# A change to a kernel

A Trainium2 kernel in Tile. Each change is traced through the code before it is run; then its result is given, and at the end why.

## The inputs

From the reference program:

~~~python
D_MODEL = 1024
BATCH = 1
SEQ = 1024
DEPTH = 1
CHUNK = 64
N_META = 16
Q_BLOCK = 128
N_PAD = Q_BLOCK - N_META
PREFIX = N_PAD + N_META
MIX_WIDTH = D_MODEL
RET_HEADS = 4
RET_DV = (MIX_WIDTH // 2) // RET_HEADS
RET_DK = RET_DV // 2
FOX_HEADS = 8
FOX_DH = (MIX_WIDTH // 2) // FOX_HEADS
D_FF = 2816
CONV_W = 3
ROPE_BASE = 10000.0
EPS = 1e-6
NEG = -1e30
RET_QK = RET_HEADS * RET_DK
RET_V = RET_HEADS * RET_DV
FOX_W = FOX_HEADS * FOX_DH
SPLIT_POINTS = (RET_QK, 2 * RET_QK, 2 * RET_QK + RET_V, 2 * RET_QK + 2 * RET_V,
                2 * RET_QK + 2 * RET_V + FOX_W, 2 * RET_QK + 2 * RET_V + 2 * FOX_W,
                2 * RET_QK + 2 * RET_V + 3 * FOX_W)
IN_WIDTH = 2 * RET_QK + 2 * RET_V + 3 * FOX_W + FOX_HEADS
kernel_name = "hymba_retention_fox_convffn_block"
_drawn_inputs = setup_inputs
def setup_inputs(seed: int = 0) -> dict:
    key = jax.random.key(seed)
    ks = jax.random.split(key, 13)
    f32 = jnp.float32
    return {
        "x": jax.random.normal(ks[0], (BATCH, SEQ, D_MODEL), f32),
        "meta_tokens": jax.random.normal(ks[1], (N_META, D_MODEL), f32),
        "attn_norm_g": 1.0 + 0.02 * jax.random.normal(ks[2], (DEPTH, D_MODEL), f32),
        "w_in": jax.random.normal(ks[3], (DEPTH, D_MODEL, IN_WIDTH), f32) * D_MODEL ** -0.5,
        "fox_forget_b": jax.random.uniform(ks[4], (DEPTH, FOX_HEADS), f32, 1.0, 5.0),
        "ret_norm_g": 1.0 + 0.02 * jax.random.normal(ks[5], (DEPTH, RET_V), f32),
        "w_out": jax.random.normal(ks[6], (DEPTH, MIX_WIDTH, D_MODEL), f32) * MIX_WIDTH ** -0.5,
        "ffn_norm_g": 1.0 + 0.02 * jax.random.normal(ks[7], (DEPTH, D_MODEL), f32),
        "w_up": jax.random.normal(ks[8], (DEPTH, D_MODEL, 2 * D_FF), f32) * D_MODEL ** -0.5,
        "conv_w": jax.random.normal(ks[9], (DEPTH, CONV_W, D_FF), f32) * CONV_W ** -0.5,
        "conv_b": 0.02 * jax.random.normal(ks[10], (DEPTH, D_FF), f32),
        "w_down": jax.random.normal(ks[11], (DEPTH, D_FF, D_MODEL), f32) * D_FF ** -0.5,
        "final_norm_g": 1.0 + 0.02 * jax.random.normal(ks[12], (D_MODEL,), f32),
    }
def setup_inputs(seed=0):
    import zlib
    import numpy as np
    out = dict(_drawn_inputs(seed))
    spreads = {}
    factors = {'attn_norm_g': 2.919,
     'ret_norm_g': 6.514,
     'ffn_norm_g': 4.136,
     'conv_b': 6.086,
     'final_norm_g': 2.891}
    for name, (base, spread) in spreads.items():
        noise = np.random.default_rng([zlib.crc32(name.encode()), seed]).standard_normal(out[name].shape)
        drawn = base * np.exp(spread * noise) if base else spread * noise
        out[name] = __import__('jax').numpy.asarray(drawn.astype(out[name].dtype))
    for name, factor in factors.items():
        out[name] = (out[name] * factor).astype(out[name].dtype)
    return out
~~~

## The kernel

This version passes the check below. Parts that the changes do not touch are left out, as marked.

~~~python
from contextlib import ExitStack, nullcontext
import numpy as np
import concourse.bass as bass
import concourse.tile as tile
from concourse import mybir
from concourse.bass import bass_isa
from concourse._compat import with_exitstack
F32 = mybir.dt.float32
F32R = mybir.dt.float32r
AF = mybir.ActivationFunctionType
ALU = mybir.AluOpType
PSUM = bass.MemoryType.PSUM
DRAM = bass.MemoryType.DRAM
P = 128
NM = 16
NF = 1024
NT = NM + NF
Q0 = 14
NQ = NT - Q0
KT = 8
NH_R = 4
NH_F = 8
NFT = 22
EPS = 1e-6
NEG = -1e30
CH_T = [(0, 346), (346, 348), (694, 346)]
CH_Q = [(0, 342), (342, 342), (684, 342)]
TT = [(0, NM)] + [(NM + P * j, P) for j in range(8)]
KTILES = [(P * j, min(P, NT - P * j)) for j in range(9)]
S_AG, S_FG, S_LG, S_RG = 0, 8, 16, 24
S_CW, S_CB, S_FB, S_END = 28, 94, 116, 124
FX = {}
# ... lines 33 to 41 left out
CHUNKS = [(14, 242), (256, 256), (512, 256), (768, 272)]
CW = 272
XG = [0, NM + 256, NM+512, NM+768, NT]
# ... lines 45 to 51 left out
RV = 3
# ... lines 53 to 57 left out
RB = 2
# ... lines 59 to 71 left out
SUME = [255, 0, 0]
OUTE = [127, 8, 66]
@with_exitstack
def tile_hymba_block(ctx, tc, xt, wrv0, wrv1, wft, wout, wup, wdn, small, cst, rope, dtab, out):
    nc = tc.nc
    act, dve, pool, pe, sp = nc.scalar, nc.vector, nc.gpsimd, nc.tensor, nc.sync
    def f(t):
        return t.bitcast(F32)
    def mk(es, name, bufs=1, **kw):
        return es.enter_context(tc.tile_pool(name=name, bufs=bufs, reuse_waits="tile", **kw))
    cp = mk(ctx, "const")
    dr = ctx.enter_context(tc.tile_pool(name="dram", bufs=1, space=DRAM))
    eps_ = ExitStack()
    pj = mk(eps_, "psj", 3, space=PSUM)
    pq = mk(eps_, "psq", 3, space=PSUM)
    pv = mk(eps_, "psv", 2, space=PSUM)
    names = {id(pj): "psj", id(pq): "psq", id(pv): "psv"}
    mix_d = [dr.tile([P, NQ], F32, name=f"mix{k}") for k in range(KT)]
    def bank(pl):
        n = names[id(pl)]
        return pl.tile([P, 512], F32, tag=n, name=n)
    sm = cp.tile([P, S_END], F32, name="sm")
    idf = cp.tile([P, P], F32, name="idf")
# ... lines 95 to 106 stand in the diff
    def rstd(d, n, src, scale, pl):
        pc, fc = (104, 10) if n == NT else (114, 9)
        ps = bank(pl)
        for c in range(fc):
            pe.matmul(ps[:pc, c:c + 1], lhsT=src[:, c::fc], rhs=ones, start=True, stop=True)
        r = cp.tile([P, 10], F32, tag="rst", name="rst", bufs=2)
        act.activation(r[:pc, :fc], ps[:pc, :fc], AF.Sqrt, bias=epsc[:pc], scale=scale)
        dve.reciprocal(r[:pc, :fc], r[:pc, :fc])
        sp.dma_start(d.rearrange("o (p c) -> (o p) c", c=fc), r[:pc, :fc])
    sp_ = mk(ctx, "st", 2)
    wa = ExitStack()
    xp = mk(wa, "xp")
    xh = xp.tile([P, KT, NT], F32R, name="xh")
    xl = xp.tile([P, KT, NT], F32R, name="xl")
    rb = xp.tile([P, NT], F32, name="rb")
    wf = mk(wa, "wf", 2)
    wge = ExitStack()
    wg = mk(wge, "wg", 2)
    def stage(nm, dt=F32):
        return sp_.tile([P, NT], dt, tag="st", name=nm)
    def load_ft(name, eng_lo, after=None):
        off = FX[name]
        hs, ls = [], []
        for half in range(2):
            raw = wf.tile([P, 520], F32, tag="raw", name="f_raw", bufs=RB)[:, :512]
            with tc.issue_after(after.ins) if after is not None else nullcontext():
                sp.dma_start(raw, wft[:, off + half * 512:off + (half + 1) * 512])
            h = wg.tile([P, 4, P], F32R, tag="fh", name="f_hi")
            l = wg.tile([P, 4, P], F32R, tag="fl", name="f_lo")
            split(h, l, raw.rearrange("p (a b) -> p a b", b=P), eng_lo)
            hs.append(h)
            ls.append(l)
        return hs, ls
    def proj_t(unit, chunks, t0):
        hs, ls = unit
        pss = [bank(pj) for _ in chunks]
        for k in range(KT):
            w_h, w_l = hs[k // 4][:, k % 4, :], ls[k // 4][:, k % 4, :]
# ... lines 145 to 149 left out
    def proj_n(wt, k, ps, t0, c0, w):
        w_h, w_l = wt[k]
# ... lines 152 to 155 left out
    def load_rv(p, wr, pool_, k):
        w = RVW[p]
        raw = pool_.tile([P, 520], F32, tag="raw", name="rv_raw", bufs=RV)
        sp.dma_start(raw[:, :w], (wrv0, wrv1)[p][:, k * w:(k + 1) * w])
        h = wr.tile([P, 520], F32R, tag="rh", name="rv_hi", bufs=8)
        l = wr.tile([P, 520], F32R, tag="rl", name="rv_lo", bufs=8)
        split(h[:, :w], l[:, :w], raw[:, :w], (dve if RVE == "dve" or (RVE == "mix" and k % 2) else pool) if p == 0 else (dve, pool)[W1[k]])
        return h, l
    def forget_gates(bb, z):
        n = 9 * NH_F
        zf = z.rearrange("p a b -> p (a b)")
        t1, t2, t3, t4 = [bb.tile([P, n], F32, tag=f"fg{i}", name=f"fg{i}") for i in range(4)]
        dve.scalar_tensor_tensor(t1, zf, -1.0, zf, op0=ALU.mult, op1=ALU.max)
        act.activation(t1, t1, AF.Exp, scale=-1.0)
        dve.tensor_scalar(t2, t1, 1.0, None, op0=ALU.add)
        dve.tensor_scalar(t3, t2, -1.0, None, op0=ALU.add)
        dve.tensor_scalar(t4, t3, 0.0, None, op0=ALU.is_equal)
        act.activation(t2, t2, AF.Ln)
        dve.tensor_tensor(t2, t2, t4, op=ALU.add)
        dve.tensor_tensor(t3, t3, t4, op=ALU.add)
        dve.reciprocal(t3, t3)
        dve.tensor_tensor(t1, t1, t3, op=ALU.mult)
        dve.tensor_tensor(t1, t1, t2, op=ALU.mult)
        dve.tensor_scalar(t2, zf, 0.0, None, op0=ALU.min)
        dve.tensor_tensor(t2, t2, t1, op=ALU.subtract)
        tri = bb.tile([P, 2 * P], F32, tag="tri", name="tri")
        sp.dma_start(tri, cst[:, P:3 * P])
        ps = bank(pq)
        pe.matmul(ps[:, :n], lhsT=tri[:, :P], rhs=t2, start=True, stop=True)
        pe.matmul(ps[:, n:2 * n], lhsT=tri[:, P:], rhs=t2, start=True, stop=True)
        cs = bb.tile([P, n], F32, tag="fg3", name="cs")
        cp_ = bb.tile([P, n], F32, tag="fg1", name="cp")
        dve.tensor_scalar(cs, ps[:, :n], -1.0, None, op0=ALU.mult)
        dve.tensor_copy(cp_, ps[:, n:2 * n])
        for j in range(1, 8):
            c = slice(NH_F * j, NH_F * (j + 1))
# ... lines 192 to 201 stand in the diff
        dts = []
        for s in range(2):
            dt = bk.tile([P, 514], F32, tag="dt", name="dt", bufs=2)
            sp.dma_start(dt, dtab[2 * p + s])
            dts.append(dt)
        rss = [bb.tile([P, P], F32, tag="rs", name="rs", bufs=2) for _ in range(2)]
        r2s = [None, None]
        if p == 0:
            z = bk.tile([P, 9, NH_F], F32, tag="z", name="z")
            pool.memset(z, 200.0)
        ev = [0]
        for b in range(4):
            T0 = NM + 256 * b
            js = ([0] if b == 0 else []) + [2 * b + 1, 2 * b + 2]
            g0, g1 = TT[js[0]][0], T0 + 256
            qs = Q0 if b == 0 else T0
            nq_ = g1 - qs
            nqs, nks, vns = {}, {}, {}
            rj = rts[max(i for i in range(len(rts)) if XT[i] <= js[-1])]
            for j in js:
                t0, r = TT[j]
                tb = bk.tile([P, 384], F32, tag="ropet", name="ropet", bufs=3)
                sp.dma_start(tb[:r], rope[p, :r, j * 384:(j + 1) * 384])
                if ps_first is not None and b == 0:
                    ps = ps_first[0][j]
                else:
                    ps = bank(pj)
                    for k in range(KT):
                        proj_n(wt, k, ps, t0, 0, rw)
                y = bk.tile([P, 4, 2, 32], F32, tag="ry", name="ry", bufs=2)
                act.activation(y[:r].rearrange("p a b c -> p (a b c)"), ps[:r, :256], AF.Copy, scale=rj[:r, j:j + 1])
# ... lines 233 to 254 left out
            for nm in ("ka", "qa", "ql", "kb", "qb"):
                ops[nm] = bk.tile([P, CW], F32R, tag=nm, name=nm, bufs=2)
                def src(j, r):
# ... lines 258 to 261 left out
                for j in js:
                    t0, r = TT[j]
# ... lines 264 to 269 left out
            for j in js:
                t0, r = TT[j]
# ... lines 272 to 284 left out
            for s in range(2):
                h = 2 * p + s
                k2, q2, ql = ops["ka" if s == 0 else "kb"], ops["qa" if s == 0 else "qb"], ops["ql"]
# ... lines 288 to 290 left out
                for (j, q_) in keys:
                    t0, r = TT[j]
# ... lines 293 to 305 left out
                po = bank(pv)
# ... lines 307 to 312 left out
                for i, (j, q_) in enumerate(keys):
                    r = TT[j][1]
                    n = g1 - q_
                    o_ = po[:, q_ - qs:nq_]
# ... lines 317 to 321 left out
                if b < 3:
# ... lines 323 to 328 left out
                    R = rss[s]
                    tmp = bb.tile([P, P], F32, tag="rtmp", name="rtmp", bufs=1)
# ... lines 331 to 344 left out
        def fin():
            for s in range(2):
# ... lines 347 to 349 left out
                if RP[p]:
                    rs_ = bb.tile([P, NQ], F32, tag="rss", name="rss")
                    pool.partition_all_reduce(rs_, sq, P, bass_isa.ReduceOp.add)
                    sp.dma_start(ro_d[h], rs_[0:1, :])
                    r = cp.tile([P, 10], F32, tag="rst", name="rst", bufs=2)
                    ro2 = ro_d[h].rearrange("o (p c) -> (o p) c", c=9)
                    sp.dma_start(r[:114, :9], ro2)
                    act.activation(r[:114, :9], r[:114, :9], AF.Sqrt, bias=epsc[:114], scale=1.0 / P)
                    dve.reciprocal(r[:114, :9], r[:114, :9])
                    sp.dma_start(ro2, r[:114, :9])
                else:
                    rstd(ro_d[h], NQ, sq, 1.0 / P, pv)
                if p == 1:
                    sp.dma_start(mix_d[h], ots[s])
            if p == 0:
                forget_gates(bb, z)
        return fin, ots
    eg = ExitStack()
    gp = mk(eg, "gp", 2, side="right")
    ra = ExitStack()
    wr = mk(ra, "wr")
    bk = mk(ra, "bk")
    sp.dma_start(sm, small)
    pool.memset(ones, 1.0)
    pool.memset(epsc, EPS)
    warm = cp.tile([P, 1], F32, name="warm")
    act.activation(warm, ones, AF.Sqrt)
    xs_ = ExitStack()
    xsp = mk(xs_, "xsp", 3)
    acc = stage("acc")
    XW = max(b - a for a, b in zip(XG, XG[1:]))
    lx = []
    wt0 = []
    zt = xsp.tile([P, 640], F32R, name="zt")
# ... lines 384 to 390 stand in the diff
        c0, c1 = XG[gi], XG[gi + 1]
        n = c1 - c0
        xs = xsp.tile([P, XW], F32, tag="xs", name="xs", bufs=XB)[:, :n]
        lx.append(sp.dma_start(xs, xt[:, k * NT + c0:k * NT + c1]))
        if gi == 0:
            wt0.append(load_rv(0, wr, xsp, k))
        g = sm[:, S_AG + k:S_AG + k + 1]
        act.activation(xh[:, k, c0:c1], xs, AF.Copy, scale=g)
        dve.scalar_tensor_tensor(xl[:, k, c0:c1], xs, g, f(xh)[:, k, c0:c1], op0=ALU.mult, op1=ALU.subtract)
        if k == 0:
            act.activation(acc[:, c0:c1], xs, AF.Square)
        else:
            sq = xsp.tile([P, XW], F32, tag="sqx", name="sq", bufs=2)[:, :n]
            if XS[gi] == 0:
                dve.tensor_tensor(sq, xs, xs, op=ALU.mult)
            elif XS[gi] == 1:
                pool.tensor_tensor(sq, xs, xs, op=ALU.mult)
            else:
                act.activation(sq, xs, AF.Square)
            (dve if XAD[gi] == 0 else pool).tensor_tensor(acc[:, c0:c1], acc[:, c0:c1], sq, op=ALU.add)
    def rt_cols(tiles, dst, c0):
        ps = bank(pv)
        for i, (t0, r) in enumerate(tiles):
            m = min(P, NT - t0)
            pe.matmul(ps[:m, i:i + 1], lhsT=acc[:, t0:t0 + m], rhs=ones, start=True, stop=True)
        n = len(tiles)
        parts = [(P, 0, n)] if tiles[-1][0] + P <= NT else [(P, 0, n - 1), (tiles[-1][1], n - 1, n)]
        for m, i, e in parts:
            r_ = dst[:m, c0 + i:c0 + e]
            act.activation(r_, ps[:m, i:e], AF.Sqrt, bias=epsc[:m], scale=1.0 / 1024)
            dve.reciprocal(r_, r_)
    for k in range(KT):
        load_x(k, 0)
        if k == KT - 1:
            rt_cols(TT[:3], rts[0], 0)
        for j in range(3):
            proj_n(wt0, k, ps_first[0][j], TT[j][0], 0, 264)
        for j in range(3):
            proj_n(wt0, k, ps_first[1][j], TT[j][0], 264, 256)
    for gi in range(1, len(rts)):
        for k in range(KT):
            load_x(k, gi)
        rt_cols(TT[XT[gi]:XT[gi + 1]], rts[gi], XT[gi])
    sp.dma_start(idf, cst[:, 0:P])
    dve.tensor_copy(idr, idf)
    ro_d = [dr.tile([1, NQ], F32, name=f"ro{h}") for h in range(4)]
    def norms():
        for i, r in enumerate(rts):
            dve.tensor_copy(r9[:, XT[i]:XT[i + 1]], r[:, XT[i]:XT[i + 1]])
        rb_d = dr.tile([1, NT], F32, name="rb_d")
        ps = bank(pv)
        pe.transpose(ps[:9, :P], r9, idf)
        act.copy(rT, ps[:9, :P])
# ... lines 444 to 455 stand in the diff
    mixg_d = [dr.tile([P, NQ], F32, name=f"mixg{h}") for h in range(7)]
    def gate(h, gt, o, late=False):
        for ps, (a, n) in zip(proj_t(load_ft(f"rg{h}", (dve, pool)[GL[h]], lx[-1] if h == 0 else None), CH_Q, Q0), CH_Q):
            dve.tensor_tensor(gt[:, a:a + n], ps[:, :n], rb[:, Q0 + a:Q0 + a + n], op=ALU.mult)
        act.activation(gt, gt, AF.Silu)
        if late:
            sp.dma_start(o, ro_d[h].to_broadcast([P, NQ]))
            dve.tensor_tensor(gt, gt, o, op=ALU.mult)
            sp.dma_start(o, mix_d[h])
        dve.scalar_tensor_tensor(gt, gt, sm[:, S_RG + h:S_RG + h + 1], o, op0=ALU.mult, op1=ALU.mult)
        sp.dma_start(mixg_d[h] if late else mix_d[h], gt)
    def scale_rows(k):
        raw, rc = stage("sraw")[:, :NQ], stage("src")[:, :NQ]
        sp.dma_start(raw, mix_d[k])
        sp.dma_start(rc, ro_d[k].to_broadcast([P, NQ]))
        dve.tensor_tensor(raw, raw, rc, op=ALU.mult)
        sp.dma_start(mixg_d[k], raw)
    gate(0, stage("gate")[:, :NQ], ots[0])
# ... lines 474 to 520 stand in the diff
            raws[u] = []
            for hf in range(2):
                raw = wf.tile([P, 520], F32, tag="raw", name="f_raw", bufs=RB)[:, :512]
                sp.dma_start(raw, wft[:, off + hf * 512:off + (hf + 1) * 512])
                raws[u].append(raw)
    def w_split(u):
        if u < len(units_w):
            wts[u] = []
            for raw in raws.pop(u):
                h = wg.tile([P, 4, P], F32R, tag="fh", name="f_hi")
# ... lines 531 to 771 stand in the diff
                ma = mk(so, "ma")
# ... lines 773 to 798 stand in the diff
    pj = mk(ctx, "psj", 3, space=PSUM)
    pq = mk(ctx, "psq", 3, space=PSUM)
    pv = mk(ctx, "psv", 2, space=PSUM)
    names.update({id(pj): "psj", id(pq): "psq", id(pv): "psv"})
    fh = ExitStack()
    hp = mk(fh, "hp", side="right")
    hss = [hp.tile([P, 2, NQ], F32R, name=f"hs{d}") for d in range(KT)]
    wo = mk(so, "wo")
    acc2 = wo.tile([P, NQ], F32, name="acc2")
    for d in range(KT):
        raw = wo.tile([P, 1024], F32, tag="raw", name="wo_raw", bufs=2)
        sp.dma_start(raw, wout[d])
        wh = wo.tile([P, 1024], F32R, tag="uh", name="wo_h", bufs=2)
        wl = wo.tile([P, 1024], F32R, tag="ul", name="wo_l", bufs=2)
        split(wh, wl, raw, pool)
        pss = [bank(pj if d % 2 == 0 else pq) for _ in CH_Q]
        for k in range(KT):
            for i, (w_, hl) in enumerate(((wh, 0), (wh, 1), (wl, 0))):
                for ps, (a, n) in zip(pss, CH_Q):
                    pe.matmul(ps[:, :n], lhsT=w_[:, k * P:(k + 1) * P], rhs=ms[k][hl][:, a:a + n],
                              start=(k == 0 and i == 0), stop=(k == KT - 1 and i == 2))
        for ps, (a, n) in zip(pss, CH_Q):
            dve.tensor_tensor(H[d][:, a:a + n], ps[:, :n], H[d][:, a:a + n], op=ALU.add)
        g = sm[:, S_FG + d:S_FG + d + 1]
        act.activation(hss[d][:, 0, :], H[d], AF.Copy, scale=g)
        dve.scalar_tensor_tensor(hss[d][:, 1, :], H[d], g, f(hss[d])[:, 0, :], op0=ALU.mult, op1=ALU.subtract)
        if d == 0:
            act.activation(acc2, H[d], AF.Square)
        else:
            sq = wo.tile([P, NQ], F32, tag="sq3", name="sq3", bufs=2)
            act.activation(sq, H[d], AF.Square)
            (pool if d < 6 else dve).tensor_tensor(acc2, acc2, sq, op=ALU.add)
# ... lines 831 to 837 left out
    def up(ft):
        hs, ls = [], []
        for half in range(2):
            raw = wu.tile([P, 1024], F32, tag="raw", name="u_raw", bufs=1)
# ... lines 842 to 856 left out
        at = fw.tile([P, NQ], F32, tag="at", name="at")
        for ps, (a, n) in zip(pa, CH_Q):
# ... lines 859 to 864 left out
        act.activation(ca, ca, AF.Silu, bias=sm[:, S_CB + ft:S_CB + ft + 1])
# ... lines 866 to 869 left out
        for ps, (a, n) in zip(pb, chb):
# ... lines 871 to 881 left out
    def down(sts, c0, n, d):
        ps = bank(pq)
        for i, (u, wh, wl) in enumerate(sts):
            w_h, w_l = wh[:, d * P:(d + 1) * P], wl[:, d * P:(d + 1) * P]
# ... lines 886 to 890 left out
    prev = []
# ... lines 892 to 900 left out
    on = es.tile([P, P], F32, name="on", bufs=1)
# ... lines 902 to 921 left out
    for ci, (c0, n) in enumerate(FCH):
        ac = es.tile([P, 512], F32, tag="ac", name="ac3")[:, :n]
        for d in range(KT):
# ... lines 925 to 928 left out
            else:
                sq = es.tile([P, 512], F32, tag="sq4", name="sq4", bufs=4)[:, :n]
                act.activation(sq, hsl, AF.Square)
                last = (pool if SUME[ci] & (1 << d) else dve).tensor_tensor(ac, ac, sq, op=ALU.add)
        ps = bank(pj)
# ... lines 934 to 939 left out
        pr = bank(pv)[:, :n]
# ... lines 941 to 945 left out
        if ci in (0, len(FCH) - 1):
# ... lines 947 to 964 left out
        for j, (t0, r) in enumerate(TT):
# ... lines 966 to 972 left out
        same = (k // 64) == (q // 64)
# ... lines 974 to 982 left out
def _pack(inputs):
# ... lines 984 to 991 left out
    base = {"rg": 1024, "fq": 1536, "fk": 2048, "fv": 2560}
# ... lines 993 to 997 left out
    sm = np.concatenate([v(a["attn_norm_g"][0]), v(a["ffn_norm_g"][0]), v(a["final_norm_g"]), v(a["ret_norm_g"][0])]
# ... lines 999 to 1016 left out
~~~

## The check

Each version is built for the chip and then run in the instruction-level simulator with its race detector on. The run must end, and the outputs must be finite and agree with the reference within bounds. A version can fail by a data race, a semaphore race, a deadlock, NaN or inf, wrong values, a read of memory that it has not written, or a refusal by the build. The simulator fills memory that was never written with NaN and refuses most reads of bytes that still belong to an earlier tile. Tile gives a tile its slot at its first write; tiles of one tag take their slots in the order in which the code first writes them, while other ready work may be reordered; a deadlock over slots is found when the kernel is built.

## Change 1, to the kernel above

~~~diff
--- before.py
+++ after.py
@@ -95,12 +95,10 @@
     idr = cp.tile([P, P], F32R, name="idr")
     ones = cp.tile([P, 1], F32, name="ones")
     epsc = cp.tile([P, 1], F32, name="epsc")
-    c_d = dr.tile([9, NH_F * P], F32, name="c_d")
+    c_d = dr.tile([3, 9 * NH_F * P], F32, name="c_d")
     rts = [cp.tile([P, 9], F32, name=f"rts{i}") for i in range(len(XG) - 1)]
-    rtk = cp.tile([P, 9], F32, name="rtk")
     r9 = cp.tile([P, 9], F32, name="r9")
     rT = cp.tile([9, P], F32, name="rT")
-    rT2 = cp.tile([9, P], F32, name="rT2")
     def split(hi, lo, src, eng_lo):
         act.copy(hi, src)
         eng_lo.tensor_tensor(lo, src, f(hi), op=ALU.subtract)
@@ -192,10 +190,15 @@
             dve.tensor_tensor(cp_[:, c], cp_[:, c], cp_[:, NH_F * (j - 1):NH_F * j], op=ALU.add)
         dve.tensor_tensor(cs[:, NH_F:], cs[:, NH_F:], cp_[:, :n - NH_F], op=ALU.subtract)
         pst = bank(pq)
-        pe.transpose(pst[:n, :P], cs, idf)
-        ct = bb.tile([P, 2 * P], F32, tag="tri", name="ct")[:n, :P]
-        act.copy(ct, pst[:n, :P])
-        sp.dma_start(c_d.rearrange("j (h p) -> (j h) p", p=P), ct)
+        ct = bb.tile([P, 2 * P], F32, tag="tri", name="ct")
+        for i in range(3):
+            c_ = bb.tile([P, n], F32R, tag="fg0", name="cpc")
+            dve.tensor_copy(c_, cs)
+            if i < 2:
+                dve.tensor_tensor(cs, cs, f(c_), op=ALU.subtract)
+            pe.transpose(pst[:n, :P], f(c_), idf)
+            act.copy(ct[:n, :P], pst[:n, :P])
+            sp.dma_start(c_d[i:i + 1, :].rearrange("o (r p) -> (o r) p", p=P), ct[:n, :P])
     def retention(p, wt, ps_first):
         rw = RVW[p] - 256
         ots = [gp.tile([P, NQ], F32, tag="g", name="ot") for _ in range(2)]
@@ -384,7 +387,6 @@
     pool.memset(f(zt), 0.0)
     for _ in range(WARM):
         pe.matmul(bank(pv), lhsT=zt[:, 0:P], rhs=zt[:, P:], start=True, stop=True)
-    pool.memset(rT2, 0.0)
     pool.memset(r9, 0.0)
     ps_first = ([bank(pj) for _ in range(3)], [bank(pq) for _ in range(3)])
     def load_x(k, gi):
@@ -444,12 +446,6 @@
         sp.dma_start(rb_d[:, 0:NM], rT[0:1, 0:NM])
         sp.dma_start(rb_d[:, NM:].rearrange("o (j p) -> (o j) p", p=P), rT[1:9, :])
         sp.dma_start(rb, rb_d.to_broadcast([P, NT]))
-        sp.dma_start(rT2[0:8, :], rb_d[:, 0:NF].rearrange("o (j p) -> (o j) p", p=P))
-        sp.dma_start(rT2[8:9, 0:NM], rb_d[:, NF:])
-    def norms_k():
-        ps = bank(pv)
-        pe.transpose(ps[:, :9], rT2, idf[:9, :9])
-        act.copy(rtk, ps[:, :9])
     xs_.close()
     bb = mk(ra, "bb")
     fin, ots = retention(0, wt0, ps_first)
@@ -474,47 +470,51 @@
     fin()
     wt1 = [load_rv(1, wr, bb, k) for k in range(KT)]
     gate(1, stage("gate")[:, :NQ], ots[1])
-    norms_k()
     retention(1, wt1, None)[0]()
     for k in range(2):
         scale_rows(k)
-    for h in (2, 3):
-        gt, o = [gp.tile([P, NQ], F32, tag="g", name=n) for n in ("gate", "aux")]
-        gate(h, gt, o, True)
     ra.close()
     wge.close()
     eg.close()
     eps_.close()
     ef = ExitStack()
-    pS, pT, pO, pj = (mk(ef, n, 2, space=PSUM) for n in ("psS", "psT", "psO", "psD"))
+    pS = mk(ef, "psS", 3, space=PSUM)
+    pO, pj = (mk(ef, n, 2, space=PSUM) for n in ("psO", "psD"))
+    pT = mk(ef, "psT", 1, space=PSUM)
     names.update({id(pS): "psS", id(pT): "psT", id(pO): "psO", id(pj): "psD"})
     fa = ExitStack()
     fp = mk(fa, "fp", 1, side="right")
     wg = mk(wa, "wx", 4)
-    NS = 1152
-    qrs = [fp.tile([P, P], F32R, name=f"qr{i}") for i in range(4)]
-    for t in qrs:
-        pool.memset(f(t), 0.0)
+    HS = (slice(0, 64), slice(64, P))
     m7 = []
-    mtri = fp.tile([P, P], F32R, name="mtri")
-    mrem = fp.tile([P, NM], F32R, name="mrem")
+    msk = fp.tile([P, P], F32R, name="msk")
     mk_ = stage("mk")
-    mb_ = mk_[:, P + NM:P + 2 * NM]
-    pool.memset(mk_[:, 0:P + 2 * NM], 0.0)
-    pool.affine_select(mk_[:, 0:P], mk_[:, 0:P], pattern=[[-1, P]], compare_op=ALU.is_ge, fill=NEG, base=0,
-                       channel_multiplier=1)
-    pool.affine_select(mk_[:, P:P + NM], mk_[:, P:P + NM], pattern=[[-1, NM]], compare_op=ALU.is_ge, fill=NEG, base=0,
-                       channel_multiplier=1)
-    pool.affine_select(mb_, mb_, pattern=[[-1, NM]], compare_op=ALU.is_ge, fill=NEG, base=-NM, channel_multiplier=1)
-    pool.affine_select(mb_, mb_, pattern=[[0, NM]], compare_op=ALU.is_ge, fill=0.0, base=-NM, channel_multiplier=1)
-    dve.tensor_tensor(mrem, mk_[:, P:P + NM], mb_, op=ALU.add)
-    dve.tensor_copy(mtri, mk_[:, 0:P])
-    class Pair:
-        pass
-    pairs = [Pair() for _ in range(4)]
-    units_w = [f"{n}{p}" for p in range(4) for n in ("fq", "fk", "fv")]
-    raws = {}
-    wts = {}
+    pool.memset(mk_[:, :P], 0.0)
+    pool.affine_select(mk_[:, :P], mk_[:, :P], pattern=[[1, P]], compare_op=ALU.is_ge, fill=NEG, base=0,
+                       channel_multiplier=-1)
+    dve.tensor_copy(msk, mk_[:, :P])
+    k1, kB, q1, qB, qm = [[fp.tile([P, NT], F32R, name=f"{n}{s}") for s in range(2)]
+                          for n in ("k1", "kB", "q1", "qB", "qm")]
+    one3 = fp.tile([3, NT], F32, name="one3")
+    pool.memset(one3, 1.0)
+    for s in range(2):
+        o = 64 - 64 * s
+        pool.memset(f(kB[s])[o:o + 32], 1.0)
+        pool.memset(f(kB[s])[o + 32:o + 64], 0.0)
+        for t in (qB[s], qm[s]):
+            pool.memset(f(t)[o:o + 64], 0.0)
+            sp.dma_start(f(t)[o:o + 3], one3)
+    vaH = [fp.tile([P, 9, 3, 64], F32R, name=f"vaH{i}") for i in range(2)]
+    vaL = [fp.tile([P, 9, 3, 64], F32R, name=f"vaL{i}") for i in range(2)]
+    for i in range(2):
+        pool.memset(f(vaH[i])[:, :, 1, :], 1.0)
+        pool.memset(f(vaL[i])[:, :, 1, :], 0.0)
+    mxs = [fp.tile([P, 9, 3], F32, name=f"mx{i}") for i in range(2)]
+    for t in mxs:
+        pool.memset(t, NEG)
+    md = [dr.tile([2, 9 * P], F32, name=f"md{i}") for i in range(2)]
+    units_w = ["fq0", "fk0", "fv0", "fq1", "fk1", "fv1", "rg2", "fq2", "fk2", "fv2", "rg3", "fq3", "fk3", "fv3"]
+    raws, wts, qst, kst = {}, {}, {}, {}
     def w_dma(u):
         if u < len(units_w):
             off = FX[units_w[u]]
@@ -531,241 +531,233 @@
                 l = wg.tile([P, 4, P], F32R, tag="fl", name="f_lo")
                 split(h, l, raw.rearrange("p (a b) -> p a b", b=P), dve)
                 wts[u].append((h, l))
-    def q_half(pr, s):
-        h_, o_ = (slice(0, 64), slice(64, P)) if s == 0 else (slice(64, P), slice(0, 64))
-        qh = fp.tile([P, NT], F32R, tag="q2h", name="q2h", bufs=3)
-        ql = fp.tile([P, NT], F32R, tag="q2l", name="q2l", bufs=3)
-        act.copy(qh[h_], pr.qst[h_])
-        dve.tensor_tensor(ql[h_], pr.qst[h_], f(qh)[h_], op=ALU.subtract)
-        sp.dma_start(f(qh)[o_], f(qh)[h_])
-        sp.dma_start(f(ql)[o_], f(ql)[h_])
-        pr.q[s] = (qh, ql)
-    def k_half(pr, s):
-        h_, o_ = (slice(0, 64), slice(64, P)) if s == 0 else (slice(64, P), slice(0, 64))
-        k2 = fp.tile([P, NT], F32R, tag="k2", name="k2", bufs=3)
-        act.copy(k2[h_], pr.kst[h_])
-        dve.tensor_tensor(k2[o_], pr.kst[h_], f(k2)[h_], op=ALU.subtract)
-        pr.k[s] = k2
-    def dense(hooks):
-        w_dma(0)
-        w_split(0)
-        u = 0
-        for p in range(4):
-            pr = pairs[p]
-            pr.q, pr.k = [None, None], [None, None]
-            for nm in ("q", "k"):
-                w_dma(u + 1)
-                st = stage(f"{nm}st")
-                for ci, (a, n) in enumerate(CH_T):
-                    ps = bank(pj)
-                    for k in range(KT):
-                        w_h, w_l = (t[:, k % 4, :] for t in wts[u][k // 4])
-                        for i, (w_, x_) in enumerate(((w_h, xh), (w_h, xl), (w_l, xh))):
-                            pe.matmul(ps[:, :n], lhsT=w_, rhs=x_[:, k, a:a + n],
-                                      start=(k == 0 and i == 0), stop=(k == KT - 1 and i == 2))
-                            yield 5
-                    if nm == "q":
-                        dve.scalar_tensor_tensor(st[:, a:a + n], ps[:, :n], 0.125, rb[:, a:a + n],
-                                                 op0=ALU.mult, op1=ALU.mult)
-                    else:
-                        dve.tensor_tensor(st[:, a:a + n], ps[:, :n], rb[:, a:a + n], op=ALU.mult)
-                    if ci == 0:
-                        w_split(u + 1)
-                if nm == "q":
-                    pr.qst = st
-                    q_half(pr, 0)
-                    if p == 0 or free[p - 1]:
-                        q_half(pr, 1)
-                    else:
-                        hooks.append(lambda pr=pr: q_half(pr, 1))
+    def v_tiles(vst, p):
+        for g0 in (0, 4, 8):
+            js = range(g0, min(9, g0 + 4))
+            r = KTILES[g0][1]
+            T = bank(pT)
+            for j in js:
+                pe.transpose(T[:r, (j - g0) * P:(j - g0 + 1) * P], vst[:, P * j:P * j + r], idf)
+            src = T[:r, :len(js) * P].rearrange("p (j s e) -> p j s e", s=2, e=64)
+            hi, lo = vaH[p % 2][:r, g0:g0 + len(js), 0::2, :], vaL[p % 2][:r, g0:g0 + len(js), 0::2, :]
+            act.copy(hi, src)
+            dve.tensor_tensor(lo, src, f(hi), op=ALU.subtract)
+    def gate_tail(h, gt):
+        act.activation(gt, gt, AF.Silu)
+        o = stage("aux")[:, :NQ]
+        sp.dma_start(o, ro_d[h].to_broadcast([P, NQ]))
+        dve.tensor_tensor(gt, gt, o, op=ALU.mult)
+        sp.dma_start(o, mix_d[h])
+        dve.scalar_tensor_tensor(gt, gt, sm[:, S_RG + h:S_RG + h + 1], o, op0=ALU.mult, op1=ALU.mult)
+        sp.dma_start(mixg_d[h], gt)
+    def dense():
+        for u, nm in enumerate(units_w):
+            kind, i_ = nm[:2], int(nm[2])
+            w_dma(u + 1)
+            chunks = CH_Q if kind in ("fq", "rg") else CH_T
+            t0 = Q0 if kind in ("fq", "rg") else 0
+            if kind in ("fq", "fk"):
+                st = fp.tile([P, NT], F32, tag=kind, name=kind)
+                (qst if kind == "fq" else kst)[i_] = st
+            else:
+                st = stage("vst" if kind == "fv" else "gate")
+                st = st[:, :NQ] if kind == "rg" else st
+            for ci, (a, n) in enumerate(chunks):
+                ps = bank(pj)
+                for k in range(KT):
+                    w_h, w_l = (t[:, k % 4, :] for t in wts[u][k // 4])
+                    for i, (w_, x_) in enumerate(((w_h, xh), (w_h, xl), (w_l, xh))):
+                        pe.matmul(ps[:, :n], lhsT=w_, rhs=x_[:, k, t0 + a:t0 + a + n],
+                                  start=(k == 0 and i == 0), stop=(k == KT - 1 and i == 2))
+                        yield 160
+                rbs = rb[:, t0 + a:t0 + a + n]
+                if kind == "fq":
+                    dve.scalar_tensor_tensor(st[:, t0 + a:t0 + a + n], ps[:, :n], 0.125, rbs, op0=ALU.mult, op1=ALU.mult)
                 else:
-                    pr.kst = st
-                    k_half(pr, 0)
-                    if p == 0 or free[p - 1]:
-                        k_half(pr, 1)
-                    else:
-                        hooks.append(lambda pr=pr: k_half(pr, 1))
-                u += 1
-            w_dma(u + 1)
-            va = fp.tile([P, 9, 2, P], F32R, tag="va", name="va", bufs=2)
-            pool.memset(f(va)[:, 8, :, :], 0.0)
-            for g0 in (0, 4, 8):
-                ps = bank(pj)
-                js = range(g0, min(9, g0 + 4))
-                for j in js:
-                    t0, r = KTILES[j]
-                    c = (j - g0) * P
-                    for k in range(KT):
-                        w_h, w_l = (t[:, k % 4, :] for t in wts[u][k // 4])
-                        for i, (w_, x_) in enumerate(((w_h, xh), (w_l, xh), (w_h, xl))):
-                            pe.matmul(ps[:r, c:c + P], lhsT=x_[:, k, t0:t0 + r], rhs=w_,
-                                      start=(k == 0 and i == 0), stop=(k == KT - 1 and i == 2))
-                            yield 2
-                for j in js:
-                    r = KTILES[j][1]
-                    c = (j - g0) * P
-                    sc = rtk[:r, j:j + 1]
-                    for s in range(2):
-                        v = ps[:r, c + 64 * s:c + 64 * s + 64]
-                        hi = va[:r, j, s, 64 * s:64 * s + 64]
-                        act.activation(hi, v, AF.Copy, scale=sc)
-                        dve.scalar_tensor_tensor(va[:r, j, s, 64 - 64 * s:P - 64 * s], v, sc, f(hi),
-                                                 op0=ALU.mult, op1=ALU.subtract)
-                if g0 == 0:
+                    dve.tensor_tensor(st[:, a:a + n], ps[:, :n], rbs, op=ALU.mult)
+                if ci == 0:
                     w_split(u + 1)
-            pr.v = va
-            u += 1
-    ORDER = (7, 0, 6, 1, 5, 2, 4, 3)
-    units = []
-    for p in range(4):
-        units += [(p, 0, j) for j in ORDER] + [(p, 0, 8)] + [(p, 1, j) for j in ORDER]
-    st_ = {}
-    def bias_rows(d, n, h):
-        sp.dma_start(d[:, 0:NM], c_d[0:1, h * P:h * P + NM].to_broadcast([n, NM]))
-        sp.dma_start(d[:, NM:].rearrange("p (j c) -> p j c", c=P),
-                     c_d[1:9, h * P:(h + 1) * P].unsqueeze(0).to_broadcast([n, 8, P]))
-    def load_bias(p, s):
-        pr = pairs[p]
-        if s == 0:
-            pr.b = [None, None]
-            pr.br = fp.tile([P, NT], F32, tag="br", name="br")
-            for i in range(2):
-                bias_rows(pr.br[16 * i:16 * i + 16], 16, 2 * p + i)
-        pr.b[s] = fp.tile([P, NT], F32, tag="bias", name="bias", bufs=2)
-        bias_rows(pr.b[s], P, 2 * p + s)
-    def blocks(w):
-        return [(a, min(512, w - a)) for a in range(0, w, 512)]
-    def part_a(u):
-        p, s, j = u
-        pr = pairs[p]
-        rem = j == 8
-        R, w = (32, NT) if rem else (P, P * (j + 1))
-        S = fp.tile([P, NS], F32, tag="S", name="S", bufs=3)
-        if rem:
-            for i in range(2):
-                for hl in range(2):
-                    pool.tensor_copy(qrs[2 * i + hl][:, 16 * i:16 * i + 16], f(pr.q[i][hl])[:, NF:NT])
-            pool.memset(S[0:32, NT:], 0.0)
-        nm = fp.tile([P, 4], F32, tag="nm", name="nm", bufs=6)
-        bs = blocks(w)
-        prev = 3.0e38
-        for bi, (a, n) in enumerate(bs):
+            if kind == "fv":
+                v_tiles(st, i_)
+                yield 1100
+            elif kind == "rg":
+                gate_tail(i_, st)
+    def prep_k(h):
+        p, s = divmod(h, 2)
+        h_, o_ = HS[s], HS[1 - s]
+        act.copy(kB[s][h_], kst[p][h_])
+        dve.tensor_tensor(k1[s][o_], kst[p][h_], f(kB[s])[h_], op=ALU.subtract)
+        sp.dma_start(f(k1[s])[h_], f(kB[s])[h_])
+        o = 64 - 64 * s
+        cd = c_d.rearrange("i (j h p) -> i j h p", h=NH_F, p=P)
+        sp.dma_start(f(kB[s])[o:o + 3, 0:NM], cd[:, 0, h, 0:NM])
+        sp.dma_start(f(kB[s])[o:o + 3, NM:].rearrange("i (j p) -> i j p", p=P), cd[:, 1:9, h, :])
+    def prep_q(h):
+        p, s = divmod(h, 2)
+        h_, o_ = HS[s], HS[1 - s]
+        c = slice(Q0, NT)
+        act.copy(q1[s][h_, c], qst[p][h_, c])
+        sp.dma_start(f(qm[s])[h_, c], f(q1[s])[h_, c])
+        dve.tensor_tensor(qB[s][h_, c], qst[p][h_, c], f(q1[s])[h_, c], op=ALU.subtract)
+        sp.dma_start(f(q1[s])[o_, c], f(q1[s])[h_, c])
+    def max_step(h, j):
+        s = h % 2
+        t0, R = KTILES[j]
+        q_ = Q0 if j == 0 else 0
+        w = min(NT, P * j + P)
+        for ci, a in enumerate(range(0, w, 512)):
+            n = min(512, w - a)
+            last = a + n == w
             ps = bank(pS)
-            last = bi == len(bs) - 1
-            if rem:
-                seq = [(qrs[2 * i + hl], pr.k[i][:, a:a + n]) for i in range(2) for hl in range(2)]
+            pe.matmul(ps[:R - q_, :n], lhsT=qm[s][:, t0 + q_:t0 + R], rhs=kB[s][:, a:a + n], start=True, stop=not last)
+            if last:
+                pe.matmul(ps[:R - q_, n - R:n], lhsT=msk[:, q_:R], rhs=idr[:, :R], start=False, stop=True)
+            dve.tensor_reduce(mxs[s][:R - q_, j, ci:ci + 1], ps[:R - q_, :n], axis=mybir.AxisListType.X, op=ALU.max)
+    def max_end(h):
+        s = h % 2
+        mf = fp.tile([P, 9], F32, tag="mf", name="mf", bufs=2)
+        dve.tensor_reduce(mf, mxs[s], axis=mybir.AxisListType.X, op=ALU.max)
+        m2 = fp.tile([P, 2, 9], F32R, tag="m2", name="m2", bufs=2)
+        dve.tensor_scalar(m2[:, 0, :], mf, -1.0, None, op0=ALU.mult)
+        dve.scalar_tensor_tensor(m2[:, 1, :], mf, -1.0, f(m2)[:, 0, :], op0=ALU.mult, op1=ALU.subtract)
+        return m2
+    def max_rows(h, m2):
+        s = h % 2
+        T = bank(pT)
+        pe.transpose(T[:18, :P], f(m2).rearrange("p a b -> p (a b)"), idf)
+        mr = fp.tile([18, P], F32, tag="mr", name="mr", bufs=2)
+        act.copy(mr, T[:18, :P])
+        sp.dma_start(md[s].rearrange("i (j p) -> (i j) p", p=P), mr)
+        o = 64 - 64 * s + 3
+        sp.dma_start(f(qB[s])[o:o + 2, Q0:P], md[s][:, 0:P - Q0])
+        sp.dma_start(f(qB[s])[o:o + 2, P:NT], md[s][:, P:NT])
+    def head_units(h):
+        us = []
+        for ci, (qs, qn) in enumerate(CHUNKS):
+            cur, w = [], 0
+            for i, (t0, r) in enumerate(KTILES):
+                if t0 >= qs + qn:
+                    break
+                q0 = max(qs, t0)
+                n = qs + qn - q0
+                if w + n > 512:
+                    us.append((h, ci, cur))
+                    cur, w = [], 0
+                cur.append((i, q0, n, w))
+                w += n
+            us.append((h, ci, cur))
+        return us
+    units = [u for h in range(NH_F) for u in head_units(h)]
+    NU = len(units) // NH_F
+    pt, po_ = {}, {}
+    def part_s(t):
+        h, ci, parts = units[t]
+        s = h % 2
+        ps = bank(pS)
+        pf = fp.tile([P, 512], F32, tag="pf", name="pf", bufs=3)
+        P2 = fp.tile([P, 2, 512], F32R, tag="P2", name="P2", bufs=4)
+        spans = []
+        for (i, q0, n, off) in parts:
+            t0, r = KTILES[i]
+            diag = q0 < t0 + r
+            for e, (k_, q_) in enumerate(((k1, q1), (kB, qB))):
+                pe.matmul(ps[:r, off:off + n], lhsT=k_[s][:, t0:t0 + r], rhs=q_[s][:, q0:q0 + n],
+                          start=(e == 0), stop=(e == 1 and not diag))
+            if diag:
+                m = t0 + r - q0
+                pe.matmul(ps[:r, off:off + m], lhsT=idr[:, :r], rhs=msk[:, q0 - t0:r], start=False, stop=True)
+            if spans and spans[-1][0] == r:
+                spans[-1][2] = off + n
             else:
-                seq = [(pr.q[s][hl][:, P * j:P * j + P], pr.k[s][:, a:a + n]) for hl in range(2)]
-            for i, (l_, r_) in enumerate(seq):
-                pe.matmul(ps[:, :n], lhsT=l_, rhs=r_, start=(i == 0), stop=(not last and i == len(seq) - 1))
-            if last:
-                m_ = n if rem else P
-                pe.matmul(ps[:, n - m_:n], lhsT=idr, rhs=mrem if rem else mtri, start=False, stop=True)
-            bias = pr.br if rem else pr.b[s]
-            dve.tensor_tensor_reduce(out=S[:R, a:a + n], in0=ps[:R, :n], in1=bias[:R, a:a + n], scale=-1.0,
-                                     scalar=prev, op0=ALU.add, op1=ALU.min, accum_out=nm[:R, bi:bi + 1])
-            prev = nm[:R, bi:bi + 1]
-        sm_ = fp.tile([P, 2], F32, tag="sums", name="sums", bufs=4)
-        act.activation(S[:R, :w], S[:R, :w], AF.Exp, scale=-1.0, bias=prev, accum_out=sm_[:R, 0:1])
-        st_[u] = (S, sm_, R, w)
-    def part_n(u):
-        S, sm_, R, w = st_[u]
-        dve.reciprocal(sm_[:R, 1:2], sm_[:R, 0:1])
-        pool.tensor_scalar(S[:R, :w], S[:R, :w], sm_[:R, 1:2], 1.0, op0=ALU.mult, op1=ALU.mult)
-    def part_b(u):
-        p, s, j = u
-        S, sm_, R, w = st_[u]
-        pts = []
-        n_p = 9 if j == 8 else j + 1
-        per = 9 if j == 8 else 4
-        for g0 in range(0, n_p, per):
-            ii = range(g0, min(n_p, g0 + per))
-            T = bank(pT)
-            for i in ii:
-                pe.transpose(T[:, (i - g0) * R:(i - g0 + 1) * R], S[:R, P * i:P * i + P], idf[:R, :R])
-            n = len(ii) * R
-            ph = fp.tile([P, 512], F32R, tag="ph", name="ph", bufs=3)
-            pl = fp.tile([P, 512], F32R, tag="pl", name="pl", bufs=3)
-            act.copy(ph[:, :n], T[:, :n])
-            dve.tensor_tensor(pl[:, :n], T[:, :n], f(ph)[:, :n], op=ALU.subtract)
-            pts += [(ph[:, (i - g0) * R:(i - g0 + 1) * R], pl[:, (i - g0) * R:(i - g0 + 1) * R]) for i in ii]
-        st_[u] = pts
-    obank = {}
-    def collect(p, s, ps, c0, n, o0):
-        pr = pairs[p]
-        h_, x_ = (slice(0, 64), slice(64, P)) if s == 0 else (slice(64, P), slice(0, 64))
-        if not hasattr(pr, "o"):
-            pr.o = fp.tile([P, NQ], F32, tag="o", name="o")
-            pr.n = 0
-        tmp = fp.tile([P, 512], F32, tag="otmp", name="otmp", bufs=2)
-        act.copy(tmp[h_, :n], ps[x_, c0:c0 + n])
-        dve.tensor_tensor(pr.o[h_, o0:o0 + n], ps[h_, c0:c0 + n], tmp[h_, :n], op=ALU.add)
-        pr.n += n
+                spans.append([r, off, off + n])
+        for r, a, b in spans:
+            act.activation(pf[:r, a:b], ps[:r, a:b], AF.Exp)
+        for r, a, b in spans:
+            act.copy(P2[:r, 0, a:b], pf[:r, a:b])
+        pt[t] = (P2, pf, spans)
+    def part_d(t):
+        P2, pf, spans = pt[t]
+        for r, a, b in spans:
+            dve.tensor_tensor(P2[:r, 1, a:b], pf[:r, a:b], f(P2)[:r, 0, a:b], op=ALU.subtract)
+    o_t = {}
+    def part_v(t):
+        h, ci, parts = units[t]
+        p, s = divmod(h, 2)
+        qs, qn = CHUNKS[ci]
+        P2 = pt.pop(t)[0]
+        last_u = t + 1 == len(units) or units[t + 1][:2] != (h, ci)
+        if (h, ci) not in po_:
+            po_[h, ci] = bank(pO)
+        po = po_[h, ci]
+        for x, (i, q0, n, off) in enumerate(parts):
+            r = KTILES[i][1]
+            vH = vaH[p % 2][:r, i, s:s + 2, :].rearrange("p a b -> p (a b)")
+            vL = vaL[p % 2][:r, i, s:s + 2, :].rearrange("p a b -> p (a b)")
+            fin = last_u and x == len(parts) - 1
+            for e, (v_, P_) in enumerate(((vH, 0), (vH, 1), (vL, 0))):
+                pe.matmul(po[:, q0 - qs:qn], lhsT=v_, rhs=P2[:r, P_, off:off + n],
+                          start=(i == 0 and e == 0), stop=(fin and e == 2))
+        if not last_u:
+            return
+        h_, o_ = HS[s], HS[1 - s]
+        if p not in o_t:
+            o_t[p] = fp.tile([P, NQ], F32, tag="o", name="o")
+        o = o_t[p]
+        c = slice(qs - Q0, qs - Q0 + qn)
+        dve.reciprocal(o[h_, c], po[o_, :qn])
+        dve.tensor_tensor(o[h_, c], po[h_, :qn], o[h_, c], op=ALU.mult)
         if p == 3:
-            act.copy(m7[0][h_, o0:o0 + n], pr.o[h_, o0:o0 + n])
-            dve.tensor_tensor(m7[1][h_, o0:o0 + n], pr.o[h_, o0:o0 + n], f(m7[0])[h_, o0:o0 + n], op=ALU.subtract)
-        elif pr.n == 2 * NQ:
-            sp.dma_start(mixg_d[4 + p], pr.o)
-    def part_c(u):
-        p, s, j = u
-        pr = pairs[p]
-        pts = st_.pop(u)
-        if j == 8:
-            ps = bank(pO)
-            for ss in range(2):
-                for i, hl in enumerate(pts):
-                    for e, t in enumerate(hl):
-                        pe.matmul(ps[:, 16 * ss:16 * ss + 16], lhsT=pr.v[:, i, ss, :], rhs=t[:, 16 * ss:16 * ss + 16],
-                                  start=(i == 0 and e == 0), stop=(i == 8 and e == 1))
-            for ss in range(2):
-                collect(p, ss, ps, 16 * ss, 16, NF - Q0)
-            return
-        g = j // 4
-        if (p, s, g) not in obank:
-            obank[p, s, g] = [bank(pO), 0]
-        ob = obank[p, s, g]
-        ps = ob[0]
-        c = (j % 4) * P
-        for i, hl in enumerate(pts):
-            for e, t in enumerate(hl):
-                pe.matmul(ps[:, c:c + P], lhsT=pr.v[:, i, s, :], rhs=t,
-                          start=(i == 0 and e == 0), stop=(i == j and e == 1))
-        ob[1] += 1
-        if ob[1] == 4:
-            q0 = Q0 if g == 0 else 0
-            collect(p, s, ps, q0, 512 - q0, 512 * g + q0 - Q0)
+            act.copy(m7[0][h_, c], o[h_, c])
+            dve.tensor_tensor(m7[1][h_, c], o[h_, c], f(m7[0])[h_, c], op=ALU.subtract)
+        elif s == 1 and ci == 3:
+            sp.dma_start(mixg_d[4 + p], o)
     def load_m(k, m):
         raw = f(m)[:, 1, :]
         sp.dma_start(raw, mixg_d[k])
-        split(m[:, 0, :], m[:, 1, :], raw, dve)
+        split(m[:, 0, :], m[:, 1, :], raw, pool)
         ms.append((m[:, 0, :], m[:, 1, :]))
     ms = []
     ENG = {mybir.EngineType.PE, mybir.EngineType.DVE, mybir.EngineType.Activation, mybir.EngineType.Pool}
-    PERIOD = 17
-    hooks = []
-    free = [False] * 4
-    dn = dense(hooks)
-    NDENSE = KT * 3 * (5 * 6 + 2 * 9)
+    LAG = 3
     so = ExitStack()
+    dn = dense()
+    done = [0]
+    def run(upto):
+        while done[0] < upto:
+            c = next(dn, 0)
+            if c == 0:
+                done[0] = 1 << 60
+            done[0] += c
+    U = KT * 9 * 160
+    V = U + 1100
+    GOAL = [2 * U + V + 5 * U // 8, 4 * U + V + 1, 4 * U + 2 * V + 3 * U // 4, 7 * U + 2 * V + 1, 7 * U + 3 * V + 3 * U // 4,
+            10 * U + 3 * V + 1, 1 << 50]
+    SPLIT = (3, 3, 4, 4, 5, 6, 7, 8, 9)
     with tc.manual_schedule(engines=ENG):
-        done = 0
-        def run(n):
-            nonlocal done
-            end = done + n
-            while done < end:
-                c = next(dn, 0)
-                if c == 0:
-                    return
-                done += c
-        load_bias(0, 0)
-        run(NDENSE)
-        for t in range(len(units) + 3):
-            p, at = divmod(t, PERIOD)
-            if p < 3:
-                want = NDENSE + p * NDENSE + (at + 1) * NDENSE // PERIOD
-                run((want - done) // 2)
-            elif p == 3 and at == 0:
-                run(1 << 30)
+        w_dma(0)
+        w_split(0)
+        run(2 * U + 1)
+        prep_k(0)
+        prep_q(0)
+        for j in range(9):
+            run(2 * U + V * (j + 2) // 12)
+            max_step(0, j)
+        run(2 * U + V * 11 // 12)
+        m2 = max_end(0)
+        prep_k(1)
+        prep_q(1)
+        run(2 * U + V + 1)
+        max_rows(0, m2)
+        run(GOAL[0])
+        for t in range(len(units) + LAG):
+            h, at = divmod(t, NU)
+            if h < 6:
+                want = GOAL[h] + (GOAL[h + 1] - GOAL[h]) * (at + 1) // NU if h < 5 else (
+                    GOAL[5] + V * (at + 1) // NU)
+                mid = (done[0] + want) // 2
+                run(mid)
+            elif h == 6 and at == 0:
+                run(1 << 50)
                 wa.close()
                 hl_ = mk(ctx, "hl")
                 H = [hl_.tile([P, NQ], F32, name=f"H{d}") for d in range(KT)]
@@ -773,26 +765,28 @@
                 m7 += [stage("m7h", F32R)[:, :NQ], stage("m7l", F32R)[:, :NQ]]
                 for d in range(KT):
                     sp.dma_start(H[d], xt[:, d * NT + Q0:(d + 1) * NT])
-            if p == 3 and at in (3, 5, 7, 9, 11, 13, 15):
+            if h in (6, 7) and at in (2, 5, 8, 11) and len(ms) < 7:
                 load_m(len(ms), ma.tile([P, 2, NQ], F32R, tag="m", name="m_sp", bufs=7))
-            if 0 <= t - 2 < len(units):
-                part_b(units[t - 2])
             if t < len(units):
-                part_a(units[t])
-                if at == 0:
-                    load_bias(p, 1)
-                if at == 8:
-                    free[p] = True
-                    while hooks:
-                        hooks.pop(0)()
-                if at == 12 and p < 3:
-                    load_bias(p + 1, 0)
-            if p < 3:
-                run(want - done)
+                part_s(t)
+                if h < 7:
+                    if at == 0 and h > 0:
+                        prep_k(h + 1)
+                    if at == 1 and h > 0:
+                        prep_q(h + 1)
+                    for j in range(9):
+                        if SPLIT[j] == at:
+                            max_step(h + 1, j)
+                    if at == SPLIT[8]:
+                        m2 = max_end(h + 1)
+                    if at == SPLIT[8] + 1:
+                        max_rows(h + 1, m2)
             if 0 <= t - 1 < len(units):
-                part_n(units[t - 1])
-            if t - 3 >= 0:
-                part_c(units[t - 3])
+                part_d(t - 1)
+            if h < 6:
+                run(want)
+            if t - LAG >= 0:
+                part_v(t - LAG)
     ms.append(m7)
     fa.close()
     ef.close()
~~~

### Trace

1. The hunks in order.
 - Tiles: `c_d` becomes [3, 9216]; `rtk` and `rT2` go, with their DMAs, memset and `norms_k`.
 - `forget_gates`: three rounds of `c_` (tag `fg0`), `pst`, `ct` (tag `tri`).
 - Late gates move into `dense` as `rg2`, `rg3`.
 - PSUM pools become 3+2+2+1. The `fp` tiles are new: `msk`, five doubled [P, NT] operands, `one3`, `vaH/vaL`, `mxs`, and DRAM `md`.
 - New steps: `v_tiles`, `gate_tail`, `prep_k`, `prep_q`, `max_step`, `max_end`, `max_rows`, `part_s/d/v`.
 - Driver: new goals; `load_m` splits on Pool.

2. Removed names. `rtk` was read only by the old V evacuation, which is gone. V is now scaled through `rb` in `dve.tensor_tensor(st[:, a:a + n], ps[:, :n], rbs...)`. `rT` and `r9` stay. Nothing printed reads the removed names.

3. `forget_gates`. `fg0` held `t1`, whose last reader is `t2 - t1`. `fg1` held `t2`, read by the tri matmuls before `cp_` is written. Each `c_` is released after its subtract and transpose, so one slot turns over three times. `ct` follows `tri` after both matmuls. `cs` loses its rounded part twice, so three pieces reach `c_d`. Row order j·8+h matches `i (j h p)`.

4. PSUM: 3+2+2+1 = 8 banks. SBUF in bytes per partition, at the dense phase:
 - `fp`: msk 512, ten operands 41600, one3 4160, va 27648, mx 216, fq/fk 8320, mf 72, m2 144, mr 1024, pf 6144, P2 16384, o 4104 = 110328.
 - Others: xh/xl 66560, rb 4160, raw 4160, wx 16384, st 8320, constants about 2600 = about 102200.
 - The total is about 212500, against 208 KiB = 212992, the usable size that the Trainium skill's SBUF page gives approximately. With small padding it still fits. Unprinted constants could matter; the printed lines show a fit.
 - After `wa.close()`, H (32832) and ma (57456) = 90288 go into the 91264 freed.

5. Are all operand rows written? For s=0, o=64. `kB` rows 0-63 come from `act.copy`, 64-95 are 1.0, 96-127 are 0, then 64-66 get c pieces. `qB` rows 64-127 are zeroed, 64-66 are ones, 67-68 get the negative maximum, and 0-63 hold q low. `qm` has q high, ones at 64-66, zeros elsewhere. Columns 0-13 of the q halves are never written; `max_step` starts at `t0 + q_` = 14, and `part_s` at q0 ≥ 14. `k1` is filled by DVE on one half and DMA on the other. Memset starts are 0, 32, 64 and 96.

6. The sum: k1·q1 = khi·qhi + klo·qhi; kB·qB = khi·qlo + c − max. The old bias entered with the same sign of c. The negative maximum is common to all keys of a query, so its error cancels.

7. Masks. `msk[k,q]` keeps 0 where q − k ≥ 0. In `max_step` the product gives out[q,k] = msk[k,q]. For j=0 it has 114 rows and 128 columns; j=4 has chunks 512 and 128 with the mask on the last 128; j=8 has chunks 512, 512, 16 with the mask on 16. In `part_s`, tile 0 of chunk 0 has m=114 of n=242; tile 8 has m=16. The mask matmul has start=False on columns whose bits the group just set.

8. Maximum rows. Unwritten `mxs` entries hold NEG, so `m2` pads with finite 1e30. `md` columns 0:114 go to queries 14-127 and 128:1040 to the rest, so no pad column is read. The transpose gives 18 rows, matching `(i j) p`.

9. Unit counts. Chunk 0: one unit of 370 columns. Chunk 1: two. Chunk 2: three. Chunk 3: tiles 0 to 5 alone (272+272 > 512), then 272+144+16 = 432. That makes NU = 13. `SPLIT[8]+1` = 10 < 13. `load_m` has eight openings for seven loads; `mixg_d[6]` is issued at t=80 and read at head 7, at=8.

10. V. Slots 0 and 2 hold the heads and slot 1 the ones. Head 0 reads [v|1], head 1 [1|v], so sums land in `o_`, as `reciprocal(o[h_, c], po[o_, :qn])` expects. Tile 0 always opens the group over all qn columns with start. `fv2` overwrites `vaH[0]` in head 3, after head 1's `part_v` calls; `fv3` overwrites `vaH[1]` in head 5, after head 3's. Head 6's first `part_v` follows `run(1 << 50)`.

11. Could the single `fq`/`fk` slot deadlock? `fq2` first writes at 5U+2V+U/3. `prep_q(3)` runs at head 2, at=1, where progress is about 4U+2V+0.75U+0.26U, just past 5U+2V: earlier. The same distance holds for `fq3` in head 4. `fq1` writes at 2U+V+U/3, after `prep_q(1)`. `kst[1]` exists for `prep_k(2)` because GOAL[1] = 4U+V+1 makes the generator run past the last evacuation.

12. Other slots. P2: t to t−3 are live, four slots. pf: two live of three. `fh/fl`: two per unit, four slots. `st`: vst, gate and aux rotate over two, each freed before the next pair; m7h and m7l come last. `pO`: the old bank is drained before the next chunk's first write.

13. Engine rules. Each DVE instruction has at most one PSUM input, and paired SBUF inputs share partitions. Pool touches SBUF only, including `split(..., pool)`. DMAs into F32R tiles carry values already rounded, or 1.0.

14. No failure is found. The riskiest access is the reuse of the one-slot `fq` tile with `prep_q(3)` close before it, closed by `prep_q(h + 1)` at `at == 1`. The remaining doubt is the small SBUF margin. The forecast is a pass.

Verdict before the run: it passes the check (chance of passing: 75 in 100).

### Result

The version passed the check.

## Why change 1 passed

A near version deadlocked:

~~~text
DeadlockException: Deadlock detected!
Tile f_raw_3496 (needed by I-3497, InstDMACopy from kernel.py::524) is waiting for a slot of tag 'raw' of pool 'wf' (bufs=2); all of that tag's slots are held by f_raw_3349, f_raw_3351.
Tile fq_3353 (needed by I-3379, InstTensorScalarPtr from kernel.py::575) is waiting for a slot of tag 'fq' (without tag= or offset=, a tile's tag is its name) of pool 'fp' (bufs=1); all of that tag's slots are held by fq_2987.
Tile psD_3414 (needed by I-3415, InstMatmult from kernel.py::570) is waiting for a slot of tag 'psD' (without tag= or offset=, a tile's tag is its name) of pool 'psD' (bufs=2); all of that tag's slots are held by psD_3354, psD_3388.
[cut]
~~~

From that version to this one (the hunks that bear on the fault; 4 others are left out):

~~~diff
--- before.py
+++ after.py
@@ -744,5 +745,7 @@
         run(2 * U + V * 11 // 12)
         m2 = max_end(0)
-        run(2 * U + V)
+        prep_k(1)
+        prep_q(1)
+        run(2 * U + V + 1)
         max_rows(0, m2)
         run(GOAL[0])
@@ -768,7 +771,7 @@
                 part_s(t)
                 if h < 7:
-                    if at == 0:
+                    if at == 0 and h > 0:
                         prep_k(h + 1)
-                    if at == 1:
+                    if at == 1 and h > 0:
                         prep_q(h + 1)
                     for j in range(9):
~~~

It could most easily have broken at the one-slot `fq` tile. Both heads of a pair read it, through `prep_q(0)` and `prep_q(1)`, and unit `fq1` needs the same slot. Its first write is the evacuation of the first chunk, at 2U+V+U/3.

`run(GOAL[0])` goes to 2U+V+5U/8, past that write. The passing version therefore issues `prep_k(1)` and `prep_q(1)` before `run(2 * U + V + 1)`, and `and h > 0` drops the later calls.

In the near version `prep_q(1)` came only at `at == 1` of head 0, after `run(GOAL[0])`. Under `tc.manual_schedule` the DVE write of `fq1` stands ahead of the reads that would free the slot. The message matches: `fq_3353` (needed by I-3379, an InstTensorScalarPtr) waits for a slot held by `fq_2987`. `psD_3354` and the two `f_raw` slots wait behind it, since the bank is not evacuated and `w_split(u + 1)` follows that evacuation. That `fq_2987` is `fq0` is likely: I-3379 fits the first chunk, whose 24 matmuls come after `psD_3354`.

The rule, one slot freed only after its last reader, comes from the code (default `bufs`) and the message. The build stopped there, so nothing reached a chip.

The trace in hindsight. Step 11 decided it: "`fq1` writes at 2U+V+U/3, after `prep_q(1)`" is the near version's fault, closed. Its figures for `fq2` recount: `prep_q(3)` stands at about 5U+2V+0.01U, the write at 5U+2V+U/3. Step 14 named that pair the riskiest; the run points to `fq1`.

Step 13 is false in "DMAs into F32R tiles carry values already rounded, or 1.0": `load_m` does `sp.dma_start(raw, mixg_d[k])` with unrounded products, which `split` then overwrites.

Step 4 rested on unprinted constants and padding; the pass settles that the space fits, and its sums recount.

To carry over. When work is issued by progress goals under a manual schedule, compare, for each one-slot tile, the goal at which the next tile is first written with the place where the last reader of the old one is issued, the start-up included.
